# A change to a kernel

A Trainium2 kernel in raw Bass. Each change is traced through the code before it is run; then its result is given, and at the end why.

## The inputs

From the reference program:

~~~python
D_MODEL = 1024
BATCH = 1
SEQ = 256
DEPTH = 4
DEC_BATCH = 8
DEC_SEQ = 8
PAST_LEN = 1024
PAGE_SIZE = 128
N_MIXERS = 3
N_RWKV = (DEPTH + 2) // 3
N_MLA = (DEPTH + 1) // 3
N_MAMBA = DEPTH // 3
RW_HEAD = 64
RW_HEADS = D_MODEL // RW_HEAD
RW_DECAY_LORA = 64
RW_AAA_LORA = 64
RW_MV_LORA = 32
RW_GATE_LORA = 160
RW_LNX_EPS = 64e-5
MLA_HEADS = 16
MLA_Q_LORA = 512
MLA_KV_LORA = 256
MLA_NOPE = 64
MLA_ROPE = 32
MLA_V = 64
MLA_SCALE = 1.0 / math.sqrt(MLA_NOPE + MLA_ROPE)
ROPE_THETA = 10000.0
Q_BLOCK = 128
MB_INNER = 2 * D_MODEL
MB_HEAD = 64
MB_HEADS = MB_INNER // MB_HEAD
MB_GROUPS = 4
MB_STATE = 128
MB_CONV = 4
MB_CONV_DIM = MB_INNER + 2 * MB_GROUPS * MB_STATE
MB_IN_DIM = MB_INNER + MB_CONV_DIM + MB_HEADS
MB_CHUNK = 128
FFN_HIDDEN = 4 * D_MODEL
NORM_EPS = 1e-6
F32 = jnp.float32
kernel_name = 'hybrid_rwkv7_mla_mamba2_decode_step'
~~~

The reference program's inputs, by name, type and shape:

~~~text
x_prompt: float32 [1, 256, 1024]
x_sample: float32 [8, 8, 1024]
cache_mla_ckv: float32 [1, 80, 128, 256]
cache_mla_kpe: float32 [1, 80, 128, 32]
state_rwkv_wkv: float32 [2, 8, 16, 64, 64]
state_rwkv_shift: float32 [2, 8, 1024]
state_ssm: float32 [1, 8, 32, 64, 128]
state_conv: float32 [1, 8, 3, 3072]
page_table: int32 [8, 8]
norm_mix: float32 [4, 1024]
norm_ffn: float32 [4, 1024]
ffn_w1: float32 [4, 1024, 4096]
ffn_w2: float32 [4, 4096, 1024]
rwkv_mu: float32 [2, 6, 1024]
rwkv_w_rkv: float32 [2, 3, 1024, 1024]
rwkv_w0: float32 [2, 1024]
rwkv_w1: float32 [2, 1024, 64]
rwkv_w2: float32 [2, 64, 1024]
rwkv_a0: float32 [2, 1024]
rwkv_a1: float32 [2, 1024, 64]
rwkv_a2: float32 [2, 64, 1024]
rwkv_v0: float32 [1, 1024]
rwkv_v1: float32 [1, 1024, 32]
rwkv_v2: float32 [1, 32, 1024]
rwkv_g1: float32 [2, 1024, 160]
rwkv_g2: float32 [2, 160, 1024]
rwkv_k_k: float32 [2, 1024]
rwkv_k_a: float32 [2, 1024]
rwkv_r_k: float32 [2, 16, 64]
rwkv_lnx_w: float32 [2, 1024]
rwkv_lnx_b: float32 [2, 1024]
rwkv_w_o: float32 [2, 1024, 1024]
mla_w_in: float32 [1, 1024, 800]
mla_q_norm: float32 [1, 512]
mla_kv_norm: float32 [1, 256]
mla_w_uq: float32 [1, 512, 16, 96]
mla_w_uk: float32 [1, 256, 16, 64]
mla_w_uv: float32 [1, 256, 16, 64]
mla_qn_norm: float32 [1, 64]
mla_qr_norm: float32 [1, 32]
mla_kn_norm: float32 [1, 64]
mla_kr_norm: float32 [1, 32]
mla_w_o: float32 [1, 1024, 1024]
mamba_w_in: float32 [1, 1024, 5152]
mamba_conv_w: float32 [1, 4, 3072]
mamba_conv_b: float32 [1, 3072]
mamba_dt_bias: float32 [1, 32]
mamba_a_log: float32 [1, 32]
mamba_d: float32 [1, 32]
mamba_norm: float32 [1, 2048]
mamba_w_o: float32 [1, 2048, 1024]
~~~

## The kernel

This version passes the check below. Parts that the changes do not touch are left out, as marked.

~~~python
from contextlib import ExitStack
import numpy as np
import concourse.bass as bass
from concourse import mybir
from concourse.alu_op_type import AluOpType as ALU
F32 = mybir.dt.float32
F32R = mybir.dt.float32r
I32 = mybir.dt.int32
ACT = mybir.ActivationFunctionType
AX = mybir.AxisListType.X
P = 128
C = 1024
KT = C // P
TP, NB, TS = 256, 8, 8
T = TP + NB * TS
# ... lines 16 to 18 left out
CK = 64
# ... lines 20 to 26 left out
SPLIT = 3
ARENA = 35400
W = KT * T
# ... lines 30 to 90 left out
    add("eps", np.tile(np.float32([EPS, 64e-5, 64 * EPS]), (P, 1)))
# ... lines 92 to 130 left out
    def tick(self, *name, also=()):
        self.n += 1
        self.new[(self.key, name)] = self.n
        for other in also:
            self.new[(self.key, other)] = self.n
        return self.sem, 1
    def at(self, *name):
        if self.old is None:
            return self.sem, 1
        return self.sem, self.old[(self.key, name)]
# ... lines 141 to 146 left out
        self.hidden = sb("residual", [P, KT, T])
        self.normed = sb("normed", [P, KT * T])
        self.v_first = sb("v_first", [P, KT, T])
        self.ring = sb("weight_ring", [P, RING, 16, P])
        self.warm = sb("sqrt_table", [P, 8])
# ... lines 152 to 158 left out
        self.ps = ctx.enter_context(nc.psum_tensor("banks", [P, 8, 512], F32))
# ... lines 160 to 163 left out
    def const(self, name, rows=slice(0, P)):
        c, n = CONST_COLS[name]
        return self.consts[rows, c:c + n]
    def eps(self, i, rows=slice(0, P)):
        return self.const("eps", rows)[:, i:i + 1]
    def param(self, name, i=0, n=1):
        c, _ = PARAM_COLS[name]
        return self.params[:, c + i:c + i + n]
# ... lines 172 to 178 left out
    def at(self, offset, *shape, rows=P):
        n = int(np.prod(shape))
        assert offset + n <= self.arena_size, (offset, shape)
        a = self.arena[0:rows, offset:offset + n]
        if len(shape) == 2:
            a = a.rearrange("p (a b) -> p a b", a=shape[0])
        elif len(shape) == 3:
            a = a.rearrange("p (a b c) -> p a b c", a=shape[0], b=shape[1])
        return a
# ... lines 188 to 199 left out
    def bank(self, i, n=512):
        return self.ps[:, i, 0:n]
    def load_panels(self, sp, reader, first, count, others={}):
# ... lines 203 to 210 left out
            self.nc.tensor.matmul(self.bank(bank), self.const("ident"), self.consts[:, 0:512], start=True, stop=True)
# ... lines 212 to 224 left out
        ins = k.nc.tensor.matmul(out[w * a:w * a + w, :], k.const("ident", slice(base, base + 16))[:, h:h + 1].to_broadcast([16, w]), src,
                                 start=True, stop=True)
# ... lines 227 to 231 left out
        self.k, self.parts, self.act_did, self.pe_did, self.vec_did = k, parts, act_did, pe_did, vec_did
# ... lines 233 to 235 left out
    def hi(self, act, i):
        if i >= len(self.parts):
            return
        if i == 0 or self.parts[i][0] != self.parts[i - 1][0]:
            self.k.wait_panel(act, self.parts[i][0])
        if i >= SPLIT:
            act.wait_ge(*self.pe_did.at("part", i - SPLIT))
        self.k.nc.scalar.activation(self.k.w_hi[:, i % SPLIT], self.raw(i), ACT.Copy).then_inc(*self.act_did.tick("w_hi", i))
    def lo(self, vec, i):
        if i >= len(self.parts):
            return
        vec.wait_ge(*self.act_did.at("w_hi", i))
        last = i + 1 == len(self.parts) or self.parts[i + 1][0] != self.parts[i][0]
        self.k.nc.vector.tensor_tensor(self.k.w_lo[:, i % SPLIT], self.raw(i), self.k.w_hi[:, i % SPLIT].bitcast(F32), ALU.subtract)\
            .then_inc(*self.vec_did.tick("w_lo", i, also=[("panel", self.parts[i][0])] if last else []))
    def ready(self, pe, i):
        pe.wait_ge(*self.vec_did.at("w_lo", i))
    def product(self, out, i, t, x_hi, x_lo, start, stop):
        mm, k = self.k.nc.tensor.matmul, self.k
        hi, lo = k.w_hi[:, i % SPLIT, t, :], k.w_lo[:, i % SPLIT, t, :]
        mm(out, hi, x_hi, start=start, stop=False)
        mm(out, hi, x_lo, start=False, stop=False)
        return mm(out, lo, x_hi, start=False, stop=stop)
def round_act(k, act, act_did, vec_did, src, hi, n, name, step="xh"):
    for i in range(n):
        act.wait_ge(*vec_did.at(name, i))
        k.nc.scalar.activation(hi[:, i, :], src(i), ACT.Copy).then_inc(*act_did.tick(step, i))
def rest_vec(k, vec, act_did, vec_did, src, hi, lo, n, step="xl", of="xh", first=0):
    for i in range(first, n):
        vec.wait_ge(*act_did.at(of, i))
        k.nc.vector.tensor_tensor(lo[:, i, :], src(i), hi[:, i, :].bitcast(F32), ALU.subtract).then_inc(*vec_did.tick(step, i))
class Stats:
    def __init__(self, k, act_did, pe_did, vec_did):
        self.k, self.act_did, self.pe_did, self.vec_did = k, act_did, pe_did, vec_did
    def square(self, act, m):
        act.wait_ge(*self.vec_did.at("res", m))
        self.k.nc.scalar.activation(self.k.normed[:, m * T:(m + 1) * T], self.k.hidden[:, m, :], ACT.Square)\
            .then_inc(*self.act_did.tick("square", m))
# ... lines 274 to 286 left out
    k.nc.scalar.activation(rs, k.bank(7, T), ACT.Sqrt, bias=k.eps(0)).then_inc(*act_did.tick("root"))
# ... lines 288 to 290 left out
    k.nc.scalar.activation(rs, k.bank(7, T), ACT.Sqrt, bias=k.eps(0)).then_inc(*act_did.tick("root"))
# ... lines 292 to 310 left out
        k.nc.vector.tensor_tensor(xl[:, i, :], xt(i), xh[:, i, :].bitcast(F32), ALU.subtract).then_inc(*vec_did.tick("xl", i))
# ... lines 312 to 323 left out
    act_did, = k.tallies("act")
# ... lines 325 to 349 left out
        self.k, self.n0, self.split, self.pool_did = k, n0, split, pool_did
        self.last = l == DEPTH - 1
        self.act_did, self.pe_did, self.vec_did = split.act_did, split.pe_did, split.vec_did
        k.panel += PANELS_FFN
        self.late = Late(k, f"norm_ffn{l}", split.act_did, split.vec_did)
# ... lines 355 to 367 left out
        k, n0, split, late = self.k, self.n0, self.split, self.late
        act_did, pe_did, vec_did = self.act_did, self.pe_did, self.vec_did
# ... lines 370 to 413 left out
    def scalar(self, act, stored=None):
        k, n0, split, act_ring = self.k, self.n0, self.split, self.act_ring
        act_did, pe_did, vec_did = self.act_did, self.pe_did, self.vec_did
# ... lines 417 to 422 left out
        def square(m):
            act.wait_ge(*vec_did.at("fres", m))
            s.activation(k.normed[:, m * T:(m + 1) * T], k.hidden[:, m, :], ACT.Square).then_inc(*act_did.tick("fsquare", m))
# ... lines 426 to 450 left out
        k, n0, split, act_ring = self.k, self.n0, self.split, self.act_ring
        act_did, pe_did, vec_did = self.act_did, self.pe_did, self.vec_did
# ... lines 453 to 476 left out
                v.tensor_tensor(act_ring[:, m % 4, :], k.bank(m % 4, T), self.rs2, ALU.mult).then_inc(*vec_did.tick("scaled", m))
# ... lines 478 to 482 left out
def out_project_pe(k, pe, split, xh, xl, nk, ready, lead=0):
    per = nk // 8
    for m in range(lead):
        split.ready(pe, m)
    for t in range(8 if lead else 0):
        ready(pe, t)
        for m in range(lead):
            ins = split.product(k.bank(m, T), m, t, xh[:, t, :], xl[:, t, :], t == 0, t == 7)
            if t == 7:
                ins.then_inc(*split.pe_did.tick("part", m))
    for i in range(lead, KT * per):
        m, q = i // per, i % per
        split.ready(pe, i)
        if m >= 4 and q == 0:
            pe.wait_ge(*split.vec_did.at("res", m - 4))
        for t in range(8):
            f = 8 * q + t
            if m == 0 and not lead:
                ready(pe, f)
            ins = split.product(k.bank(m % 4, T), i, t, xh[:, f, :], xl[:, f, :], f == 0, f == nk - 1)
        ins.then_inc(*split.pe_did.tick("part", i))
def out_project_act(k, act, split, nk, late):
    per = nk // 8
    stats = Stats(k, split.act_did, split.pe_did, split.vec_did)
    for i in range(KT * per):
        split.hi(act, i + SPLIT)
        if i % per == per - 1 and i >= per:
            stats.square(act, i // per - 1)
            late.hi(act, i // per - 1)
    act.wait_ge(*split.vec_did.at("res", KT - 1))
    late.hi(act, KT - 1)
    stats.square(act, KT - 1)
def out_project_vec(k, vec, split, nk, late):
    per = nk // 8
    for i in range(KT * per):
        split.lo(vec, i + SPLIT)
        if i % per == per - 1:
            m = i // per
            vec.wait_ge(*split.pe_did.at("part", i))
            k.nc.vector.tensor_tensor(k.hidden[:, m, :], k.hidden[:, m, :], k.bank(m % 4, T), ALU.add)\
                .then_inc(*split.vec_did.tick("res", m))
            if m:
                late.lo(vec, m - 1)
    late.lo(vec, KT - 1)
class Late:
    def __init__(self, k, gain, act_did, vec_did):
        self.k, self.gain, self.act_did, self.vec_did = k, gain, act_did, vec_did
        self.xh, self.xl = k.rounded(0, KT, T), k.rounded(W, KT, T)
    def hi(self, act, m):
        self.k.nc.scalar.activation(self.xh[:, m, :], self.k.hidden[:, m, :], ACT.Copy, scale=self.k.param(self.gain, m))\
            .then_inc(*self.act_did.tick("late_hi", m))
    def lo(self, vec, m):
        vec.wait_ge(*self.act_did.at("late_hi", m))
        self.k.nc.vector.scalar_tensor_tensor(self.xl[:, m, :], self.k.hidden[:, m, :], self.k.param(self.gain, m),
                                              self.xh[:, m, :].bitcast(F32), ALU.mult, ALU.subtract)\
            .then_inc(*self.vec_did.tick("late_lo", m))
RW = dict(R=0, K=W, V=2 * W, LW=3 * W, A=4 * W, G=5 * W, DX=6 * W, MA=7 * W, MB=9 * W, LH=11 * W,
          BK=7 * W, AR=9 * W, TMP=11 * W, ZM=6 * W, BON=0, HG=5 * W, HB=5 * W + T, PC=5 * W + 2 * T)
def stage_rwkv_front(k, l, j):
    nc, io = k.nc, k.io
    act_did, pe_did, vec_did = k.tallies("act", "pe", "vec")
    moved = k.sem("shift_moved")
    stored = k.sem("shift_stored")
    res = j > 0
# ... lines 547 to 550 left out
    split = Split(k, [(p0 + n // 2 + (0 if n < 8 else 2 + j), n % 2) for n in range(24)], act_did, pe_did, vec_did)
    R, K, V, A, DX = (k.at(RW[n], KT, T) for n in ("R", "K", "V", "A", "DX"))
    LW, CUM, SG = (k.at(RW[n], KT, T) for n in ("LW", "G", "DX"))
    x = k.normed[:, :].rearrange("p (a b) -> p a b", a=KT)
    P_ = x
    AR, BK = k.at(RW["AR"], KT * NCK, P), k.at(RW["BK"], KT * NCK, P)
# ... lines 557 to 560 left out
    hi = {m: k.rounded(buf[m], KT, T) for m in buf}
    lo = {m: k.rounded(buf[m] + W, KT, T) for m in buf}
    hw, hg, hb = (k.arena[:, RW["LH"] + i * T:RW["LH"] + (i + 1) * T] for i in range(3))
    rs = k.arena[:, RW["DX"]:RW["DX"] + T]
# ... lines 565 to 582 left out
    part = {(what, m): 8 * a + m for a, what in enumerate("KRV") for m in range(KT)}
    mix_of = {"K": 1, "R": 0, "V": 2}
    with nc.Block() as block:
# ... lines 586 to 612 left out
            def rest(p, *tiles):
                for i in tiles or range(KT):
                    vec.wait_ge(*act_did.at("mix_hi", p, i))
                    v.tensor_tensor(lo[p][:, i, :], raw[p][:, i, :], hi[p][:, i, :].bitcast(F32), ALU.subtract)\
                        .then_inc(*vec_did.tick("mix_lo", p, i))
# ... lines 618 to 747 left out
        def _(pe):
# ... lines 749 to 767 left out
            for n, (what, m) in enumerate(plan):
# ... lines 769 to 797 left out
                elif what == "A":
                    ins = mm(out, k.tile(la, 8 + m)[64:128, :], hw[64:128, :], start=True, stop=True)
                    also = [("panel", la)] if m == KT - 1 else []
                elif what == "SG":
                    pe.wait_ge(*act_did.at("tile", tile["hb", 0]))
                    ins = mm(out, k.tile(lv, 8 + m)[32:64, :], hb[32:64, :], start=True, stop=True)
                    also = [("panel", lv)] if m == KT - 1 else []
                else:
# ... lines 806 to 811 left out
                    also = [("part", w)]
# ... lines 813 to 816 left out
        def _(act):
            s = nc.scalar
            s.activation(rs, k.bank(7, T), ACT.Sqrt, bias=k.eps(0)).then_inc(*act_did.tick("root"))
# ... lines 820 to 827 left out
            for n, (what, m) in enumerate(plan):
# ... lines 829 to 845 left out
                elif what in ("LW", "A", "SG"):
                    if what == "SG" and m == 0:
                        act.wait_ge(*vec_did.at("mix", 0, KT - 1))
                    dst, bias = {"LW": (LW, "w0"), "A": (A, "a0"), "SG": (SG, "v0")}[what]
# ... lines 850 to 882 left out
def stage_rwkv_scan(k, j):
    nc, io = k.nc, k.io
    act_did, pe_did, vec_did, pool_did = k.tallies("act", "pe", "vec", "pool")
    state_in = k.sem("state_in")
    stored = k.sem("state_stored")
    V = k.at(RW["V"], KT, T)
    AR = k.at(RW["AR"], KT * NCK, P)
    BK = k.at(RW["BK"], KT * NCK, P)
    Y = k.at(RW["K"], KT, T)
# ... lines 892 to 915 left out
    with nc.Block() as block:
        @block.sync
        def _(sp):
# ... lines 919 to 921 left out
            for i in range(2):
                fs = slice(4 * i * NB, 4 * (i + 1) * NB)
# ... lines 924 to 961 left out
                        ins = nc.tensor.transpose(k.ps[:, 4 * g, (f % 4) * P:(f % 4 + 1) * P], src, k.const("ident"))
# ... lines 963 to 1095 left out
        def _(vec):
# ... lines 1097 to 1103 left out
            for c in range(NCK):
# ... lines 1105 to 1123 left out
                        v.tensor_tensor(TT[g], TT[g], b3(g, 2)[:, 0:4, :], ALU.add).then_inc(*vec_did.tick("T", c, g, lev))
# ... lines 1125 to 1131 left out
                            v.tensor_copy(YM[g], b3(g, 1)[:, 0:4, :]).then_inc(*vec_did.tick("Y", c, g, lev))
# ... lines 1133 to 1147 left out
                for g in range(2):
                    fs = slice(4 * g, 4 * g + 4)
# ... lines 1150 to 1192 left out
def stage_rwkv_output(k, l, j, state_stored):
    nc = k.nc
    act_did, pe_did, vec_did, pool_did = k.tallies("act", "pe", "vec", "pool")
# ... lines 1196 to 1198 left out
    Y, BON, G = (k.at(RW[n], KT, T) for n in ("K", "BON", "V"))
    hg, hb = k.at(RW["HG"], T), k.at(RW["HB"], T)
    flat = lambda a: a.rearrange("p a b -> p (a b)")
    SQ, RS = k.at(RW["AR"], KT, T), k.at(RW["BK"], T, rows=16)
    yh, yl = k.rounded(RW["BK"] + W, KT, T), k.rounded(RW["BK"] + 2 * W, KT, T)
    split = out_split(k, p0, KT, act_did, pe_did, vec_did)
    halves = [(g, slice(4 * g, 4 * g + 4)) for g in range(2)]
    allbanks = k.ps[:, :, 0:T]
    ffn = Ffn(k, l, KT, split, pool_did)
    y_stored = k.sem("y_stored")
    with nc.Block() as block:
# ... lines 1210 to 1252 left out
            nc.scalar.activation(RS, k.bank(0, T)[0:16, :], ACT.Sqrt, bias=k.eps(1, slice(0, 16))).then_inc(*act_did.tick("root"))
# ... lines 1254 to 1257 left out
        def _(vec):
            v = nc.vector
            def gated(i):
                vec.wait_ge(*vec_did.at("b", i))
                vec.wait_ge(*act_did.at("gate", i))
                v.tensor_tensor(Y[:, i, :], Y[:, i, :], G[:, i, :], ALU.mult).then_inc(*vec_did.tick("gated", i))
            def rest(i):
                rest_vec(k, vec, act_did, vec_did, lambda m: Y[:, m, :], yh, yl, i + 1, first=i)
# ... lines 1266 to 1288 left out
HEADS = 16
# ... lines 1290 to 1295 left out
ML_SQ = ML["KN"] + 16 * 640
# ... lines 1297 to 1305 left out
def stage_mla_project(k, l):
    nc, io = k.nc, k.io
    act_did, pe_did, vec_did = k.tallies("act", "pe", "vec")
    landed = k.sem("mla_weights")
    stored = k.sem("mla_stored")
# ... lines 1311 to 1314 left out
    KN, VT = k.at(ML["KN"], KT, TP), k.at(ML["VT"], 2, C)
# ... lines 1316 to 1319 left out
    SQ = k.at(o + 7 * T, KT, T)
# ... lines 1321 to 1325 left out
    xh, xl = k.rounded(o + 15 * T, KT, T), k.rounded(o + 23 * T, KT, T)
# ... lines 1327 to 1333 left out
    split = Split(k, parts, act_did, pe_did, vec_did)
# ... lines 1335 to 1337 left out
    with nc.Block() as block:
# ... lines 1339 to 1350 left out
        def _(pe):
# ... lines 1352 to 1354 left out
            for n, (what, m) in enumerate(kinds):
# ... lines 1356 to 1372 left out
                also = []
                if what in ("qa", "c", "kp"):
# ... lines 1375 to 1379 left out
                    also = [("part", n)]
                elif what in ("qn", "qp"):
                    part = 7 + (n - 7) // 2
# ... lines 1383 to 1385 left out
                    if (n - 7) % 2 == 1:
                        also = [("part", part)]
# ... lines 1388 to 1510 left out
def stage_mla_prompt(k):
    nc, io = k.nc, k.io
    act_did, pe_did, vec_did, pool_did = k.tallies("act", "pe", "vec", "pool")
# ... lines 1514 to 1516 left out
    KN, VT, OT = k.at(ML["KN"], KT, TP), k.at(ML["VT"], 2, C), k.at(ML["OT"], KT, T)
# ... lines 1518 to 1521 left out
    pages, SQ = k.at(ML["KN"], 16, 640), k.at(ML_SQ, C)
# ... lines 1523 to 1529 left out
    with nc.Block() as block:
# ... lines 1531 to 1603 left out
        def _(pool):
# ... lines 1605 to 1607 left out
            for g in range(NG):
                if g >= 2:
                    pool.wait_ge(*pe_did.at("s", g - 2))
                for a in range(4):
                    rows = slice(32 * a, 32 * a + 32)
# ... lines 1613 to 1619 left out
        def _(vec):
            v = nc.vector
            def first(g):
# ... lines 1623 to 1644 left out
            for g in range(NG + 1):
# ... lines 1646 to 1649 left out
                if g == 2:
# ... lines 1651 to 1653 left out
                    for a in range(4):
                        rows = slice(32 * a, 32 * a + 32)
# ... lines 1656 to 1710 left out
def stage_mla_sample(k):
    nc, io = k.nc, k.io
    act_did, pe_did, vec_did, pool_did = k.tallies("act", "pe", "vec", "pool")
    landed = [k.sem("pages_a"), k.sem("pages_b")]
# ... lines 1715 to 1717 left out
    SQ = [k.at(ML_SQ + 1024 * i, HEADS, 64) for i in range(2)]
# ... lines 1719 to 1737 left out
    with nc.Block() as block:
# ... lines 1739 to 1754 left out
        def _(pe):
            mm = nc.tensor.matmul
            def tile(b, kt):
# ... lines 1758 to 1768 left out
                if kt < NPG:
# ... lines 1770 to 1774 left out
                    for half in range(2):
                        out, cols = k.ps[:, 2 * (q % 2) + half, :], slice(half * 512, half * 512 + 512)
                        for rc in range(2):
                            hi, lo = (c[q % 3][:, rc * P:(rc + 1) * P] for c in (ct_hi, ct_lo))
# ... lines 1779 to 1791 left out
                nc.tensor.transpose(k.ps[:, 6, 0:P], mx[:, 0:P], k.const("ident")).then_inc(*pe_did.tick("mt", b))
# ... lines 1793 to 1798 left out
            def spread(b):
                pe.wait_ge(*vec_did.at("diag", b))
                mm(k.ps[:, 6, P:2 * P], k.const("ones"), diag[:, 0:P], start=True, stop=True).then_inc(*pe_did.tick("mb", b))
            def values(b):
# ... lines 1803 to 1806 left out
                for part in range(2):
                    for kt in range(9):
                        rows = slice(0, P if kt < 8 else TS)
# ... lines 1810 to 1833 left out
        def _(act):
# ... lines 1835 to 1846 left out
            def root(q):
                act.wait_ge(*vec_did.at("ss", q))
                s.activation(ss[:, 32 + 16 * (q % 2):48 + 16 * (q % 2)], ss[:, 16 * (q % 2):16 * (q % 2) + 16], ACT.Sqrt,
                             bias=k.eps(2)).then_inc(*act_did.tick("root", q))
            for b in range(NB + 1):
                for kt in range(9):
                    if b < NB and kt < NPG:
# ... lines 1854 to 1861 left out
                        s.activation(SQ[q % 2].rearrange("p a b -> p (a b)"),
                                     k.ps[:, 2 * (q % 2):2 * (q % 2) + 2, :].rearrange("p a b -> p (a b)"), ACT.Square)\
                            .then_inc(*act_did.tick("sq", q))
# ... lines 1865 to 1877 left out
        def _(vec):
            v = nc.vector
            def rest_page(q):
                if q <= last_tile:
                    vec.wait_ge(*act_did.at("ct_hi", q))
                    v.tensor_tensor(ct_lo[q % 3], pages[:, slot(q // NPG, q % NPG), 256:512], ct_hi[q % 3].bitcast(F32),
                                    ALU.subtract).then_inc(*vec_did.tick("ct_lo", q))
            vec.wait_ge(*act_did.at("root_new"))
            v.reciprocal(rk_all, rk_all).then_inc(*vec_did.tick("rk_all"))
            for b in range(NB + 1):
                for kt in range(9):
                    if b < NB:
# ... lines 1890 to 1893 left out
                        if kt < NPG:
                            q = b * NPG + kt
                            s1, rk = ss[:, 16 * (q % 2):16 * (q % 2) + 16], ss[:, 32 + 16 * (q % 2):48 + 16 * (q % 2)]
                            vec.wait_ge(*act_did.at("sq", q))
                            v.tensor_reduce(s1, SQ[q % 2], AX, ALU.add).then_inc(*vec_did.tick("ss", q))
                            vec.wait_ge(*act_did.at("root", q))
                            v.reciprocal(rk, rk).then_inc(*vec_did.tick("rk", q))
# ... lines 1901 to 1930 left out
                    if b and kt == 0:
# ... lines 1932 to 1934 left out
                        v.tensor_scalar(diag[:, 0:P], k.const("ident"), m1[:, 0:1], None, ALU.mult).then_inc(*vec_did.tick("diag", b - 1))
                    if b and kt == 2:
                        vec.wait_ge(*pe_did.at("mb", b - 1))
                        sb = S[(b - 1) % 2]
                        v.tensor_tensor(sb, sb, bcm(k.ps[:, 6, P:2 * P], 9), ALU.subtract).then_inc(*vec_did.tick("sub", b - 1))
# ... lines 1940 to 1942 left out
                    if b and kt == 5:
                        vec.wait_ge(*pe_did.at("pv", b - 1))
                        v.reciprocal(rden[:, 0:P], k.ps[:, 7, 256:384]).then_inc(*vec_did.tick("rd", b - 1))
# ... lines 1946 to 1951 left out
def stage_mla_output(k, l):
    nc = k.nc
    act_did, pe_did, vec_did, pool_did = k.tallies("act", "pe", "vec", "pool")
# ... lines 1955 to 1958 left out
    split = out_split(k, p0, KT, act_did, pe_did, vec_did)
    ffn = Ffn(k, l, KT, split, pool_did)
    with nc.Block() as block:
# ... lines 1962 to 1965 left out
        def _(pe):
# ... lines 1967 to 1972 left out
            out_project_pe(k, pe, split, oh, ol, KT, lambda e, i: e.wait_ge(*vec_did.at("xl", i)))
# ... lines 1974 to 1978 left out
        def _(act):
# ... lines 1980 to 1984 left out
            for i in range(KT):
                nc.scalar.activation(oh[:, i, :], OT[:, i, :], ACT.Copy).then_inc(*act_did.tick("xh", i))
# ... lines 1987 to 1998 left out
MH = 32
MT = 16
MB, _o = {}, 0
for _n, _s in (("XBC", 24 * T), ("ZS", MT * T), ("Y", MT * T), ("AC", T), ("DT", T), ("EA", T), ("TE", T), ("TM", 9 * MH),
               ("EE", 10 * MH), ("REST", 0)):
    MB[_n] = _o
    _o += _s
def stage_mamba_project(k, l):
    nc, io = k.nc, k.io
    act_did, pe_did, vec_did, pool_did = k.tallies("act", "pe", "vec", "pool")
    landed = k.sem("conv_in")
    stored = k.sem("conv_stored")
    p0 = k.panel
    k.panel += 21
    XBC, ZS, DT = k.at(MB["XBC"], 24, T), k.at(MB["ZS"], MT, T), k.at(MB["DT"], T)
    o = MB["REST"]
    NS = 3
# ... lines 2016 to 2018 left out
    acc = [k.at(o + T * i, T) for i in range(NS)]
# ... lines 2020 to 2024 left out
    SQ = k.at(o, KT * T)
    o += KT * T
    rs = k.at(o, T)
# ... lines 2028 to 2032 left out
    xh, xl = k.rounded(MB["Y"], KT, T), k.rounded(MB["Y"] + W, KT, T)
    split = Split(k, [(p0 + n // 2, n % 2) for n in range(ntile)], act_did, pe_did, vec_did)
    xt = lambda i: x[:, i * T:(i + 1) * T]
    with nc.Block() as block:
        @block.sync
        def _(sp):
            sp.dma_start(cin.rearrange("p a b -> p (a b)"), io["conv_in"]).then_inc(landed, 16)
            k.load_panels(sp, vec_did, p0, 21 - RING)
        @block.tensor
        def _(pe):
            for n in range(ntile):
# ... lines 2044 to 2046 left out
                for i in range(KT):
                    if n == 0:
                        pe.wait_ge(*vec_did.at("xl", i))
                    ins = split.product(k.bank(n % 4, T), n, i, xh[:, i, :], xl[:, i, :], i == 0, i == KT - 1)
                ins.then_inc(*pe_did.tick("part", n))
        @block.scalar
        def _(act):
            s = nc.scalar
            entry_act(k, act, act_did, vec_did, rs, split, xt, xh)
            for n in range(ntile):
                act.wait_ge(*pe_did.at("part", n))
                b = k.bank(n % 4, T)
                if n < 16:
                    s.activation(ZS[:, n, :], b, ACT.Silu).then_inc(*act_did.tick("t", n))
# ... lines 2061 to 2070 left out
                else:
                    s.activation(DT, b, ACT.Identity, bias=k.param("dt_bias")).then_inc(*act_did.tick("t", n))
                if n >= 17:
                    i = n - 17
                    act.wait_ge(*vec_did.at("conv", i))
                    s.activation(XBC[:, i, :], acc[i % NS], ACT.Silu, bias=k.param("conv_b", i)).then_inc(*act_did.tick("xbc", i))
                split.hi(act, n + SPLIT)
        @block.gpsimd
        def _(pool):
# ... lines 2080 to 2087 left out
            nc.gpsimd.dma_start(io["conv_out"], cout.rearrange("p a b -> p (a b)")).then_inc(stored, 16)
            pool.wait_ge(stored, 16)
        @block.vector
        def _(vec):
# ... lines 2092 to 2095 left out
            vec.wait_ge(landed, 16)
            vec.wait_ge(*pool_did.at("zero", NS - 1))
            for i in range(24):
# ... lines 2099 to 2103 left out
                for j in range(3):
# ... lines 2105 to 2108 left out
                    v.scalar_tensor_tensor(accs(i), raws(i)[:, :, j:j + TS], w, accs(i), ALU.mult, ALU.add)\
                        .then_inc(*vec_did.tick("tap", i, j, also=[("conv", i)] if j == 2 else []))
# ... lines 2111 to 2116 left out
def stage_mamba_decay(k):
    nc = k.nc
    act_did, pe_did, vec_did = k.tallies("act", "pe", "vec")
    AC4, DT4 = k.at(MB["AC"], T), k.at(MB["DT"], T)
    AC, DT, TE = (k.at(MB[n], T, rows=MH) for n in ("AC", "DT", "TE"))
    TM, TN = k.at(MB["TM"], 3, 3 * MH), k.at(MB["DT"], 3 * MH)
    state_in = [k.sem(f"ssm_in{i}") for i in range(5)]
# ... lines 2124 to 2133 left out
    with nc.Block() as block:
        @block.sync
        def _(sp):
            for i, buffer in enumerate(ssm_buffers(k)):
                sp.dma_start(buffer, k.io["ssm"][i]).then_inc(state_in[i], 16)
        @block.scalar
        def _(act):
# ... lines 2141 to 2144 left out
            s.activation(t2, t1, ACT.Exp, scale=-1.0).then_inc(*act_did.tick("e"))
            act.wait_ge(*act_did.at("e"))
            s.activation(t1, t2, ACT.Ln, bias=1.0).then_inc(*act_did.tick("ln"))
# ... lines 2148 to 2159 left out
        def _(vec):
# ... lines 2161 to 2163 left out
                ins = v.tensor_copy(pick[r, :], k.const("ident", r)[:, r])
# ... lines 2165 to 2175 left out
            v.tensor_copy(ends[:, 2:10], AC[:, TP + TS - 1::TS]).then_inc(*vec_did.tick("ends"))
            vec.wait_ge(*vec_did.at("ends"))
            v.tensor_tensor(dg, bcm(k.const("ident", slice(0, MH))[:, 0:MH], 10), bc(ends, MH), ALU.mult).then_inc(*vec_did.tick("dg"))
            v.tensor_tensor(TE[:, 0:TP].rearrange("p (a b) -> p a b", a=2), bc(ends[:, 0:2], P),
                            AC[:, 0:TP].rearrange("p (a b) -> p a b", a=2), ALU.subtract)
            v.tensor_tensor(TE[:, TP:T].rearrange("p (a b) -> p a b", a=NB), bc(ends[:, 2:10], TS),
                            AC[:, TP:T].rearrange("p (a b) -> p a b", a=NB), ALU.subtract).then_inc(*vec_did.tick("te"))
# ... lines 2183 to 2233 left out
def ssm_buffers(k):
    arena = [k.at(MB["REST"] + 6144 + 2048 * i, 2048) for i in range(2)]
    return arena + [k.ring[:, (k.panel + 2 + i) % RING, :, :].rearrange("p a b -> p (a b)") for i in range(RING)]
def stage_mamba_scan(k, state_in):
    nc, io = k.nc, k.io
    act_did, pe_did, vec_did, pool_did = k.tallies("act", "pe", "vec", "pool")
    state_out = [k.sem(f"ssm_out{i}") for i in range(5)]
    prompt_out = k.sem("ssm_prompt_out")
    flat = lambda a: a.rearrange("p a b -> p (a b)")
    XBC, Y = k.at(MB["XBC"], 24, T), k.at(MB["Y"], MT, T)
    ACS, pick = k.rounded(MB_ACS, T), k.rounded(MB_PICK, MH)
    eye_r, mask_p, mask_s = k.rounded(MB["AC"], P), k.rounded(MB["AC"] + P, P), k.rounded(MB["AC"] + 2 * P, 64)
    TM, TN, EE = k.at(MB["TM"], 9, MH), k.at(MB["DT"], 3 * MH), k.at(MB["EE"], 10, MH)
    TMS = [flat(TM)[:, 96 * i + 64:96 * i + 80] for i in range(3)]
    o = MB["REST"]
    XDT, XDW, HT = (k.at(o + 2048 * i, MH, 64) for i in range(3))
    HB = ssm_buffers(k)
    SEG = [k.at(o + 10240 + 512 * i, 512) for i in range(4)]
    CB = [k.at(o + 12288, 4, P), k.at(MB["EA"], 4, P)]
# ... lines 2253 to 2255 left out
    YI = k.normed[:, 0:1024].rearrange("p (a b) -> p a b", a=MT)
    BM = [k.normed[:, 1024 + 256 * p:1280 + 256 * p].rearrange("p (a b) -> p a b", a=2) for p in range(4)]
    YTK = [k.normed[:, 2048:2560], k.at(MB_CM, 512)]
# ... lines 2259 to 2263 left out
    unit_no = {u: n for n, u in enumerate(u for it in range(SCAN_ITERS) for u in scan_units(it))}
    plan = list(unit_no)
    bank_of = lambda u: 4 + unit_no[u] % 3
    copied = lambda u: u[0] in ("BT2", "BT", "CB2", "CB") or u[:2] == ("H", 0)
    with nc.Block() as block:
        @block.sync
        def _(sp):
            def stored(b):
                sp.wait_ge(state_out[b % 5], 16 * (b // 5 + 1))
            for b in range(NB):
                sp.wait_ge(*vec_did.at("unit", ("S", b, 1, 1)))
                sp.dma_start(io["ssm_sample"][b], HB[b % 5]).then_inc(state_out[b % 5], 16)
                if 1 <= b < 4:
                    stored(b - 1)
                    sp.dma_start(HB[b - 1], io["ssm"][b + 4]).then_inc(state_in[b - 1], 16)
                if b == 5:
                    stored(3)
                    k.load_panels(sp, None, k.panel, 1 - RING)
                    stored(4)
                    k.load_panels(sp, None, k.panel, 2 - RING)
            for g in range(4):
                sp.wait_ge(*vec_did.at("unit", ("H", 1, g)))
# ... lines 2286 to 2294 stand in the diff
            ident = k.const("ident")
            def seg(n):
                c, q = step(n)
                if n >= 2:
                    pe.wait_ge(*act_did.at("e", n - 2))
                pe.wait_ge(*vec_did.at("mask"))
                out = k.bank(2 + n % 2)
                if c == 2:
                    mm(out[:, 0:256], eye_r, mask_s.unsqueeze(1).to_broadcast([P, 4, 64]), start=True, stop=True)
                    for i in range(4):
                        for h in range(2):
                            head = 16 * (q // 2) + 8 * h + 4 * (q % 2) + i
                            ins = mm(out[half[h], 64 * i:64 * i + 64], pick[0:64, head:head + 1].bitcast(F32).to_broadcast([64, 64]),
                                     ACS[0:64, smp].bitcast(F32), start=False, stop=True, skip_group_check=True)
                else:
                    mm(out, eye_r, mask_p.unsqueeze(1).to_broadcast([P, 4, P]), start=True, stop=True)
                    rows = half[n % 2]
                    for i in range(4):
                        head = 4 * q + i
                        ins = mm(out[:, i * P:i * P + P], pick[rows, head:head + 1].to_broadcast([64, P]), ACS[rows, tokens(c)],
                                 start=False, stop=True, skip_group_check=True)
                ins.then_inc(*pe_did.tick("seg", n))
            def outputs(n):
# ... lines 2318 to 2327 left out
                else:
                    pe.wait_ge(*vec_did.at("unit", ("XT", c, q // 2)))
                    if c:
                        pe.wait_ge(*act_did.at("unit", ("H", 0, q // 2)))
                        for i in range(2):
                            f = 2 * q + i
                            mm(k.ps[:, n % 2, 256 + i * P:256 + i * P + P], flat(HT)[:, f * P:(f + 1) * P], XBC[:, 20 + q // 2, tokens(c)],
# ... lines 2335 to 2340 left out
            def unit(u):
                n, out = unit_no[u], k.bank(bank_of(u))
                if n >= 3:
                    pe.wait_ge(*(act_did if copied(plan[n - 3]) else vec_did).at("unit", plan[n - 3]))
                if u[0] == "XT2":
                    for a in range(4):
                        for h in range(2):
                            ins = mm(out[half[h], a * P:a * P + P], XBC[:, 8 * u[1] + 4 * h + a, smp], ident, start=True, stop=True)
# ... lines 2349 to 2375 left out
                else:
                    _, b, a, h = u
                    rows = slice(64 * h + 32 * (b // 4), 64 * h + 32 * (b // 4) + 32)
# ... lines 2379 to 2382 left out
            def read(b):
                pe.wait_ge(state_in[b % 5], 16 * (b // 5 + 1))
# ... lines 2385 to 2438 left out
        def _(pool):
# ... lines 2440 to 2447 left out
            for it in range(SCAN_ITERS):
# ... lines 2449 to 2470 left out
                if 3 <= it < 19:
                    b, i = divmod(it - 3, 2)
                    pool.wait_ge(*pe_did.at("read", b))
                    part = HB[b % 5][:, 1024 * i:1024 * i + 1024].rearrange("p (h d) -> p h d", d=64)
                    g_.tensor_tensor(part, part, bc(EE[:, 2 + b, 16 * i:16 * i + 16], 64), ALU.mult).then_inc(*pool_did.tick("hb", b, i))
        @block.vector
        def _(vec):
# ... lines 2478 to 2481 left out
            def outputs(n):
# ... lines 2483 to 2499 left out
                for i in range(2):
                    f = 2 * q + i
                    ins = v.scalar_tensor_tensor(Y[:, f, tok], XBC[:, f, tok], k.param("d_skip", f), k.ps[:, n % 2, i * P:i * P + P],
                                                 ALU.mult, ALU.add)
                if c:
                    ins.then_inc(*vec_did.tick("yd", n))
                    vec.wait_ge(*vec_did.at("yd", n))
                    ins = v.tensor_tensor(Y[:, two, tok], Y[:, two, tok], YT, ALU.add)
                ins.then_inc(*vec_did.tick("y", n))
            def unit(u):
                src = k.bank(bank_of(u))
# ... lines 2511 to 2522 left out
                elif u[0] == "H":
# ... lines 2524 to 2529 left out
                    part = flat(HT)[:, 512 * g:512 * g + 512]
                    ins = v.tensor_tensor(part, part, src, ALU.add)
                elif u[0] == "YT":
                    tok = slice(TP + 32 * u[1], TP + 32 * u[1] + 32)
                    vec.wait_ge(*pe_did.at("unit", u))
                    for g in range(4):
                        fs = slice(4 * g, 4 * g + 4)
                        ins = v.tensor_tensor(Y[:, fs, tok], Y[:, fs, tok], src.rearrange("p (a g t) -> p a g t", a=4, g=4)[:, :, g, :], ALU.mult)
                else:
                    _, b, a, h = u
                    part = HB[b % 5][:, 1024 * a + 512 * h:1024 * a + 512 * h + 512]
                    vec.wait_ge(*pool_did.at("hb", b, a))
                    vec.wait_ge(*pe_did.at("unit", u))
                    ins = v.tensor_tensor(part, part, src, ALU.add)
                ins.then_inc(*vec_did.tick("unit", u))
            for it in range(SCAN_ITERS):
                if it >= 3:
                    outputs(it - 3)
                for u in scan_units(it):
                    if not copied(u):
                        unit(u)
                if it == 0:
                    vec.wait_ge(*act_did.at("unit", ("BT2",)))
                    for p in range(4):
# ... lines 2554 to 2570 stand in the diff
            k.load_panels(sp, vec_did, p0, 8 + PANELS_FFN)
# ... lines 2572 to 2619 stand in the diff
    "shift": (2, P, KT * NB), "wkv": (2, P, KT * NB * CK), "w_uk": (P, 2048), "w_ukT": (P, 2048), "w_uv": (P, 2048),
    "pages": (POOL, P, 640), "conv_in": (P, 576), "ssm": (NB, P, 2048), "page_table": (1, NB * NPG),
}
OUTPUTS = {
    "y": (P, KT * T), "ckv": (P, 2 * T), "kpe": (32, T), "shift_out": (2, P, KT * 9), "wkv_prompt": (2, P, 512),
    "wkv_sample": (2, P, KT * NB * CK), "conv_out": (P, 648), "ssm_prompt": (P, 2048), "ssm_sample": (NB, P, 2048),
}
def build(nc, old):
# ... lines 2628 to 2632 left out
    with ExitStack() as ctx:
        k = Kit(nc, ctx, io, old)
        stage_load(k)
        for l in range(DEPTH):
            if l % 3 == 0:
                stage_rwkv_front(k, l, l // 3)
                state_stored = stage_rwkv_scan(k, l // 3)
                stage_rwkv_output(k, l, l // 3, state_stored)
            elif l % 3 == 1:
                stage_mla_project(k, l)
                stage_mla_prompt(k)
                stage_mla_sample(k)
                stage_mla_output(k, l)
# ... lines 2646 to 2653 stand in the diff
    kk, m = -(-w.shape[0] // P) * P, -(-w.shape[1] // P) * P
    full = np.zeros((kk, m), np.float32)
    full[:w.shape[0], :w.shape[1]] = w
    return full.reshape(kk // P, P, m // P, P).transpose(0, 2, 1, 3)
def pack_panels(d):
    out = []
    def panel(tiles):
        tiles = list(tiles) + [np.zeros((P, P), np.float32)] * (16 - len(tiles))
# ... lines 2662 to 2738 left out
def kernel(**inputs):
# ... lines 2740 to 2749 left out
    rows = lambda w: w.reshape(2, P, C).transpose(1, 0, 2).reshape(P, 2 * C)
# ... lines 2751 to 2783 left out
~~~

## The check

Each version is built for the chip and then run in the instruction-level simulator with its race detector on. The run must end, and the outputs must be finite and agree with the reference within bounds. A version can fail by a data race, a semaphore race, a deadlock, NaN or inf, wrong values, a read of memory that it has not written, or a refusal by the build. The simulator fills memory that was never written with NaN and refuses most reads of bytes that still belong to an earlier tile.

## Change 1, to the kernel above

~~~diff
--- before.py
+++ after.py
@@ -2286,9 +2286,6 @@
                 sp.dma_start(io["ssm_prompt"][:, 512 * g:512 * g + 512], flat(HT)[:, 512 * g:512 * g + 512]).then_inc(prompt_out, 16)
             stored(7)
             k.load_panels(sp, None, k.panel, 0)
-            stored(5)
-            stored(6)
-            sp.wait_ge(prompt_out, 64)
         @block.tensor
         def _(pe):
             mm = nc.tensor.matmul
@@ -2554,17 +2551,25 @@
                         v.tensor_scalar(flat(BM[p]), BT2, k.const("seq4")[:, p:p + 1], None, ALU.mult).then_inc(*vec_did.tick("bm", p))
             vec.wait_ge(*vec_did.at("unit", ("YT", 1)))
             v.tensor_tensor(Y[:, :, smp], Y[:, :, smp], YI, ALU.add).then_inc(*vec_did.tick("yfin"))
-def stage_mamba_output(k, l):
+    return [(state_out[0], 32), (state_out[1], 32), (prompt_out, 64)]
+def stage_mamba_output(k, l, states_stored):
     nc = k.nc
     act_did, pe_did, vec_did, pool_did = k.tallies("act", "pe", "vec", "pool")
     p0 = k.panel
     k.panel += 8
     ZS, Y = k.at(MB["ZS"], MT, T), k.at(MB["Y"], MT, T)
-    SQ, RS = k.at(MB["XBC"], MT, T), k.at(MB["REST"], 4, T)
+    SQ, RS = k.at(MB["XBC"], MT, T), k.at(MB["REST"], T)
+    RSB = k.at(MB["XBC"] + MT * T, 4, T)
+    part_sum = [k.at(MB["AC"] + T * i, T) for i in range(4)]
     yh = k.rounded(MB["REST"] + 4 * T, MT, T)
     yl = k.rounded(MB["ZS"], MT, T)
     split = out_split(k, p0, MT, act_did, pe_did, vec_did)
     ffn = Ffn(k, l, 2 * KT, split, pool_did)
+    opened = [(0, 0), (1, 0), (0, 1), (1, 1), (0, 2), (0, 3)]
+    order = opened + [(1, 2), (1, 3)] + [(m, g) for m in range(2, KT) for g in range(4)]
+    number = {mg: n for n, mg in enumerate(order)}
+    bank_of = lambda n: n if n < 7 else 3 + (n - 7) % 4
+    by_pool = (1, 3)
     with nc.Block() as block:
         @block.sync
         def _(sp):
@@ -2572,48 +2577,128 @@
         @block.vector
         def _(vec):
             v = nc.vector
-            for g in range(4):
+            def gated(g):
                 fs = slice(4 * g, 4 * g + 4)
                 v.tensor_tensor(Y[:, fs, :], Y[:, fs, :], ZS[:, fs, :], ALU.mult).then_inc(*vec_did.tick("z", g))
-            for i in range(SPLIT):
+            def rest(g):
+                for f in range(4 * g, 4 * g + 4):
+                    vec.wait_ge(*act_did.at("xh", f))
+                    v.scalar_tensor_tensor(yl[:, f, :], Y[:, f, :], k.param("m_norm", f), yh[:, f, :].bitcast(F32), ALU.mult, ALU.subtract)\
+                        .then_inc(*vec_did.tick("xl", f))
+            def scaled(n):
+                m, g = order[n]
+                vec.wait_ge(*pe_did.at("acc", n))
+                if n >= 4:
+                    vec.wait_ge(*pool_did.at("added", n - 4))
+                v.tensor_tensor(part_sum[n % 4], k.bank(bank_of(n), T), RSB[:, g, :], ALU.mult)\
+                    .then_inc(*vec_did.tick("times", n, also=[("res", m)] if g == 3 else []))
+            gated(0)
+            split.lo(vec, 0)
+            gated(2)
+            rest(0)
+            split.lo(vec, 2)
+            rest(1)
+            split.lo(vec, 1)
+            rest(2)
+            rest(3)
+            vec.wait_ge(*act_did.at("root"))
+            v.reciprocal(RS, RS).then_inc(*vec_did.tick("rs"))
+            vec.wait_ge(*act_did.at("rsb", 3))
+            for i in range(3, 2 * KT + 3):
                 split.lo(vec, i)
-            for g in range(4):
-                vec.wait_ge(*act_did.at("root", g))
-                v.reciprocal(RS[:, g, :], RS[:, g, :]).then_inc(*vec_did.tick("rs", g))
-                vec.wait_ge(*vec_did.at("rs", g))
-                for f in range(4 * g, 4 * g + 4):
-                    v.scalar_tensor_tensor(Y[:, f, :], Y[:, f, :], k.param("m_norm", f), RS[:, g, :], ALU.mult, ALU.mult)\
-                        .then_inc(*vec_did.tick("n", f))
-                if g:
-                    rest_vec(k, vec, act_did, vec_did, lambda i: Y[:, i, :], yh, yl, 4 * g, first=4 * g - 4)
-            rest_vec(k, vec, act_did, vec_did, lambda i: Y[:, i, :], yh, yl, MT, first=MT - 4)
-            out_project_vec(k, vec, split, MT, ffn.late)
+                scaled(2 * i - 6)
+                scaled(2 * i - 5)
+                if i >= 6 and i % 2 == 0:
+                    ffn.late.lo(vec, i // 2 - 3)
+            ffn.late.lo(vec, KT - 1)
             ffn.vector(vec)
         @block.gpsimd
         def _(pool):
+            for g in by_pool:
+                fs = slice(4 * g, 4 * g + 4)
+                nc.gpsimd.tensor_tensor(Y[:, fs, :], Y[:, fs, :], ZS[:, fs, :], ALU.mult).then_inc(*pool_did.tick("z", g))
+            for n, (m, g) in enumerate(order):
+                pool.wait_ge(*vec_did.at("times", n))
+                if g:
+                    pool.wait_ge(*pool_did.at("added", number[m, g - 1]))
+                nc.gpsimd.tensor_tensor(k.hidden[:, m, :], k.hidden[:, m, :], part_sum[n % 4], ALU.add)\
+                    .then_inc(*pool_did.tick("added", n, also=[("res", m)] if g == 3 else []))
             ffn.gpsimd(pool)
         @block.scalar
         def _(act):
+            s = nc.scalar
+            s.activation(k.warm[:, 0:1], k.eps(0), ACT.Sqrt)
+            for landed, count in states_stored:
+                act.wait_ge(landed, count)
+            split.hi(act, 0)
+            def halves(g):
+                act.wait_ge(*(pool_did if g in by_pool else vec_did).at("z", g))
+                for f in range(4 * g, 4 * g + 4):
+                    s.activation(yh[:, f, :], Y[:, f, :], ACT.Copy, scale=k.param("m_norm", f)).then_inc(*act_did.tick("xh", f))
+                fs = slice(4 * g, 4 * g + 4)
+                s.activation(SQ[:, fs, :], Y[:, fs, :], ACT.Square).then_inc(*act_did.tick("sq", g))
+            halves(0)
+            split.hi(act, 2)
+            halves(1)
+            split.hi(act, 1)
+            halves(2)
+            halves(3)
+            act.wait_ge(*pe_did.at("mean"))
+            s.activation(RS, k.bank(7, T), ACT.Sqrt, bias=k.eps(0)).then_inc(*act_did.tick("root"))
             for g in range(4):
-                fs = slice(4 * g, 4 * g + 4)
-                act.wait_ge(*vec_did.at("z", g))
-                nc.scalar.activation(SQ[:, fs, :], Y[:, fs, :], ACT.Square).then_inc(*act_did.tick("sq", g))
-            for i in range(SPLIT):
+                act.wait_ge(*pe_did.at("spread", g))
+                s.activation(RSB[:, g, :], k.bank(6 + g % 2, T), ACT.Copy).then_inc(*act_did.tick("rsb", g))
+            def square(m):
+                s.activation(k.normed[:, m * T:(m + 1) * T], k.hidden[:, m, :], ACT.Square).then_inc(*act_did.tick("square", m))
+            for i in range(3, 2 * KT + 3):
                 split.hi(act, i)
-            for g in range(4):
-                act.wait_ge(*pe_did.at("mean", g))
-                nc.scalar.activation(RS[:, g, :], k.bank(4 + g, T), ACT.Sqrt, bias=k.eps(0)).then_inc(*act_did.tick("root", g))
-            round_act(k, act, act_did, vec_did, lambda i: Y[:, i, :], yh, MT, "n")
-            out_project_act(k, act, split, MT, ffn.late)
+                m = i // 2 - 3
+                if i >= 6 and i % 2 == 0:
+                    act.wait_ge(*pool_did.at("res", m))
+                    ffn.late.hi(act, m)
+                    square(m)
+            act.wait_ge(*pool_did.at("res", KT - 1))
+            ffn.late.hi(act, KT - 1)
+            square(KT - 1)
             ffn.scalar(act)
         @block.tensor
         def _(pe):
+            mm = nc.tensor.matmul
+            def group(n):
+                m, g = order[n]
+                i = 2 * m + g // 2
+                split.ready(pe, i)
+                if n >= 7:
+                    pe.wait_ge(*vec_did.at("times", n - 4))
+                for t in range(4):
+                    f = 4 * g + t
+                    if n < 6:
+                        pe.wait_ge(*vec_did.at("xl", f))
+                    ins = split.product(k.bank(bank_of(n), T), i, f % 8, yh[:, f, :], yl[:, f, :], t == 0, t == 3)
+                ins.then_inc(*pe_did.tick("acc", n, also=[("part", i)] if g % 2 else []))
+            def means(pair):
+                for g in pair:
+                    pe.wait_ge(*act_did.at("sq", g))
+                for i in range(4):
+                    for g in pair:
+                        ins = mm(k.ps[32 * g:32 * g + 32, 7, 0:T], k.const("mean512")[:, 0:32], SQ[:, 4 * g + i, :], start=i == 0, stop=i == 3)
+                return ins
+            for n in range(4):
+                group(n)
+            means((0, 1))
+            group(4)
+            means((2, 3)).then_inc(*pe_did.tick("mean"))
+            group(5)
+            pe.wait_ge(*vec_did.at("rs"))
             for g in range(4):
-                pe.wait_ge(*act_did.at("sq", g))
-                for i in range(4):
-                    ins = nc.tensor.matmul(k.bank(4 + g, T), k.const("mean512"), SQ[:, 4 * g + i, :], start=i == 0, stop=i == 3)
-                ins.then_inc(*pe_did.tick("mean", g))
-            out_project_pe(k, pe, split, yh, yl, MT, lambda e, i: e.wait_ge(*vec_did.at("xl", i)))
+                if g >= 2:
+                    pe.wait_ge(*act_did.at("rsb", g - 2))
+                rows = slice(32 * g, 32 * g + 32)
+                mm(k.bank(6 + g % 2, T), k.const("ident", rows)[:, 32 * g:32 * g + 1].to_broadcast([32, P]), RS[rows, :],
+                   start=True, stop=True).then_inc(*pe_did.tick("spread", g))
+            pe.wait_ge(*act_did.at("rsb", 2))
+            for n in range(6, len(order)):
+                group(n)
             ffn.tensor(pe)
 INPUTS = {
     "x": (P, KT * T), "consts": CONSTS.shape, "params": (P, NPARAM), "panels": (PANELS, P, 16 * P),
@@ -2646,8 +2731,8 @@
             else:
                 stage_mamba_project(k, l)
                 state_in = stage_mamba_decay(k)
-                stage_mamba_scan(k, state_in)
-                stage_mamba_output(k, l)
+                states_stored = stage_mamba_scan(k, state_in)
+                stage_mamba_output(k, l, states_stored)
         assert k.panel == PANELS, (k.panel, PANELS)
     return k.new
 def to_tiles(w):
~~~

### Trace

1. Hunks in order.
   - Scan sync queue: drops `stored(5)`, `stored(6)` and `sp.wait_ge(prompt_out, 64)`.
   - Scan end: returns three (semaphore, count) pairs.
   - Output head: RS shrinks to one T. RSB is at XBC+16T (4T) and four `part_sum` tiles start at AC. `order`, `number` and `bank_of` are new.
   - Vector: gating of groups 0 and 2, the `xl` remainders, one reciprocal, and `scaled` into `part_sum`.
   - Pool: gating of groups 1 and 3, and the residual adds.
   - Scalar: a warm write, the store waits, `halves`, `root`, four `rsb` copies, `square`.
   - Tensor: 32 groups, means in bank 7, spreads in banks 6 and 7.
   - Build: passes the list on.

2. Removed store waits. Can a store still be reading bytes that the next stage writes? T = 256+64 = 320. yh covers REST+1280 to REST+6400. HT is REST+4096 to 6144 and HB[0] is REST+6144 to 8192, so yh overlaps both. Only ACT writes yh, and `for landed, count in states_stored: act.wait_ge(landed, count)` precedes `halves(0)`. state_out[0] counts b=0 and b=5, hence 32. state_out[1] counts b=1 and b=6, hence 32. prompt_out counts four DMAs, hence 64. Each second store follows a wait on the first: `stored(0)` at b=1, `stored(1)` at b=2. Every wait therefore needs every increment. HB[2] lies in the ring and keeps `stored(7)`. RS at REST+0..320 lies in XDT, which no listed store reads.

3. Overlays. XBC is 24T, ZS and Y are 16T each, and AC, DT, EA, TE are T each and contiguous, so `part_sum` fills exactly 4T. SQ is XBC 0..16T and RSB is 16T..20T. Late's xh and xl are 0..2W, also 16T, and overwrite SQ. Does `late.hi` overwrite squares that PE still reads? ACT waits `mean`, incremented by the last matmul of `means((2, 3))`. The Trainium skill's TensorE page says matmuls complete in program order, so both pairs are finished. RSB stays clear of Late.

4. yl lies over ZS. Does `rest(1)` overwrite ZS tiles 4..7 while Pool gates with them? `rest(1)` waits `xh` 4..7, and ACT wrote those after `pool_did.at("z", 1)`. Group 3 is the same through `z` 3. Groups 0 and 2 go through vector's own `z`, relayed by ACT. The read of Y in `rest` is ordered by the same chain.

5. Weight parts. i = 2m + g//2, so the first six groups use i = 0, 2, 0, 2, 1, 1, then 3, 3, 4, 4. The part index matches f//8 and `f % 8` picks the tile. Part 0 ticks at n=2, part 2 at n=3, part 1 at n=5, part 3 at n=7; beyond that, part i ticks at n=2i+1. Slots i%3: `hi(3)` waits part 0, `hi(4)` part 1, `hi(5)` part 2. Taking part 2 before part 1: `hi(2)` tests for its panel change itself, and `hi(1)` shares part 0's panel if parts are paired two to a panel; out_split's body is left out, but its 16 parts over 8 panels agree with that. `lo(1)` then carries the panel tick, after `lo(0)`.

6. Banks. n=0..6 use banks 0..6, then n=7→3, 8→4, 9→5, 10→6, 11→3, 31→3. `group(n)` waits `times` n-4 from n=7: n=7 waits times 3 (bank 3), n=10 waits times 6 (bank 6), n=31 waits times 27 (bank 3). Each names the bank's previous user. Bank 6 also holds spreads 0 and 2: spread 2 waits `rsb` 0, and group 6 comes after `rsb` 2. Bank 7 holds means, then spreads 1 and 3: spread 1 follows `rs`, which follows `root`, the reader of the means. Spread 3 waits `rsb` 1. For later use of bank 7, group 7 waits times 3, and vector waited `rsb` 3 before any `scaled`.

7. Interleaved means: does one group's start clear another's bits? The outputs are partitions 32g..32g+31 of bank 7. The Trainium skill's PSUM page puts the cleared region at bank × quadrant and calls groups in different quadrants independent. Four K=128 matmuls with mean512 give each quadrant its group's mean in all 32 rows, and ACT's root reads 128 written rows. The spread multiplies `ident[rows, 32g:32g+1]`, which is one only at row 32g, by `RS[rows, :]`; that broadcasts group g's factor to 128 partitions. Spreads from different row tiles into one bank are separated by the `rsb` waits.

8. Arithmetic. yh and yl hold Y·gain, the group sum is multiplied by RSB for its g, and Pool adds it to hidden. The factor depends only on token and group, so it commutes with the sum over f.

9. Deadlock, by trips. PE's first six groups need lo 0, 2, 1 and xl 0..15. Vector issues these before waiting on `root`, and ACT issues all `halves` before waiting on `mean`. Means need only sq. Then i=3: `hi(3)` needs part 0, done. i=6: `lo(6)` needs `hi(6)`, which needs part 3 at n=7, which needs times 3, made at i=4. ACT at i=6 waits pool `res` 0, n=5, made from times 5 at vector's i=5. Middle, i=10: `hi(10)` needs part 7, n=15, which needs times 11, made at i=8; ACT's res 2 is n=11. Last, i=18: scaled 30 and 31, res 6 from n=27, then res 7 from n=31. `late.lo(6)` and `late.lo(7)` follow their `late_hi`. No cycle appears.

10. `part_sum` and hidden. Vector waits `added` n-4 before reusing a slot. Pool waits `times` n, and for g>0 the `added` of the preceding group of that m. Pool touches SBUF only; vector reads one PSUM input. ACT waits pool `res` before `late.hi` and `square`, and `late.lo` reads hidden behind `late_hi`. PSUM is never given to Pool.

11. Ffn entry. Its tensor body is left out. Could it write banks 3..6 while vector still reads n=28..31? Its first part, 16, is ready at i=16, before scaled 26. Vector's `res` names remain, attached to `times` of g=3, so a wait on res 7 covers n=31. Banks 0..2 have no reader after n=2. Which banks it opens first is not printed. The name `scaled` belongs to Ffn, and the new tick is `times`, so they do not collide. The warm write is one column on ACT, with no printed reader.

12. Forecast. The riskiest new access is ACT's yh write over HT and HB[0] with the scan's stores possibly in flight; it is closed by the `states_stored` loop ahead of `halves(0)`. The next is bank 6 and 7 sharing, closed by the `rs` and `rsb` waits. The remaining doubt is the unprinted Ffn bank order. A pass is expected.

Verdict before the run: it passes the check (chance of passing: 82 in 100).

### Result

The version passed the check. It also gave the right result on a Trainium2 chip.

## Why change 1 passed

A near version deadlocked:

~~~text
DeadlockException: Deadlock detected!
simulate(): machine quiescent with 36 timeline(s) still parked — deadlock:
  core 0 I-18654: parked on SemWait { wait: SyncWait { sync_type: semaphore, id: 171, ant_name: Some("vec40"), wait_mode: sem_ge_imm, wait_value: Some(36), wait_reg: None }, receive_overhead_ns: 0 }
  core 0 I-18788: parked on SemWait { wait: SyncWait { sync_type: semaphore, id: 172, ant_name: Some("pool40"), wait_mode: sem_ge_imm, wait_value: Some(3), wait_reg: None }, receive_overhead_ns: 7 }
[cut]
~~~

From that version to this one:

~~~diff
--- before.py
+++ after.py
@@ -2592,5 +2592,5 @@
                     vec.wait_ge(*pool_did.at("added", n - 4))
                 v.tensor_tensor(part_sum[n % 4], k.bank(bank_of(n), T), RSB[:, g, :], ALU.mult)\
-                    .then_inc(*vec_did.tick("scaled", n, also=[("res", m)] if g == 3 else []))
+                    .then_inc(*vec_did.tick("times", n, also=[("res", m)] if g == 3 else []))
             gated(0)
             split.lo(vec, 0)
@@ -2619,5 +2619,5 @@
                 nc.gpsimd.tensor_tensor(Y[:, fs, :], Y[:, fs, :], ZS[:, fs, :], ALU.mult).then_inc(*pool_did.tick("z", g))
             for n, (m, g) in enumerate(order):
-                pool.wait_ge(*vec_did.at("scaled", n))
+                pool.wait_ge(*vec_did.at("times", n))
                 if g:
                     pool.wait_ge(*pool_did.at("added", number[m, g - 1]))
@@ -2670,5 +2670,5 @@
                 split.ready(pe, i)
                 if n >= 7:
-                    pe.wait_ge(*vec_did.at("scaled", n - 4))
+                    pe.wait_ge(*vec_did.at("times", n - 4))
                 for t in range(4):
                     f = 4 * g + t
~~~

The easiest place to break was the tick's name. `tick` stores `self.new[(self.key, name)] = self.n`, so a second tick of one name in one tally overwrites the first, and `at` then returns the later count. Ffn shares `split.vec_did` and already has `vec_did.tick("scaled", m)`. This rule comes from the code.

Here the new tick is `vec_did.tick("times", n, ...)`, and both `pool.wait_ge(*vec_did.at("times", n))` and PE's wait use that name, so Pool asks for the count of group n's own multiply and PE for that of group n-4.

The near version used `scaled` in those three places. For every index that Ffn ticks too, Pool and PE then wait for a count that the vector queue reaches only in `ffn.vector`. Vector cannot get there: at n=4 it waits `added` 0. Pool's two `z` ticks plus `added` 0 make 3, which matches I-18788 parked on `pool40` at 3.

By recount, 36 on `vec40` is the tick of `split.lo(vec, 7)`, so I-18654 is likely the sync queue's panel load, a consequence of the stop. Pool's own parked wait is not in the printed part of the message. Ffn's index range is not printed.

The trace in hindsight. The forecast was right. Step 11 decided it: "The name `scaled` belongs to Ffn, and the new tick is `times`", which is exactly the difference from the near version. Step 9's cycle check depends on it, since its `times` counts are the group's own.

Recounted: yh ends at REST+6400, n=31 uses bank 3, and `times` 11 is made at i=8.

Step 5 rested on out_split's unprinted pairing, step 11 on Ffn's unprinted bank order. The pass settles both for the simulator, and the chip gave the right result.

To carry over. When a change adds a tick to a tally that a later stage in the same block shares, check that no other tick uses that name and index. Here the later tick silently replaces the count that earlier waits read.
